# A change to a kernel

A Trainium2 kernel in raw Bass. Each change is traced through the code before it is run; then its result is given, and at the end why.

## The inputs

From the reference program:

~~~python
D_MODEL = 1024
BATCH = 1
SEQ = 512
DEPTH = 1
CHUNK = 64
N_META = 16
Q_BLOCK = 128
ATT_HEADS = 8
ATT_HEAD_DIM = 64
ATT_WIDTH = ATT_HEADS * ATT_HEAD_DIM
SSM_WIDTH = 512
SSM_GROUP = 16
SSM_GROUPS = SSM_WIDTH // SSM_GROUP
SSM_STATE = 64
N_BRANCHES = 2
IN_COLS = 3 * ATT_WIDTH + ATT_HEADS + SSM_WIDTH + N_BRANCHES * D_MODEL
SPLIT_IDX = [ATT_WIDTH, 2 * ATT_WIDTH, 3 * ATT_WIDTH, 3 * ATT_WIDTH + ATT_HEADS,
             3 * ATT_WIDTH + ATT_HEADS + SSM_WIDTH]
PEER_HEADS = 8
N_KEYS = 128
N_EXPERTS = N_KEYS * N_KEYS
PEER_TOPK = 16
KEY_DIM = 256
HALF_KEY = KEY_DIM // 2
RMS_EPS = 1e-6
NEG_INF = -1e30
kernel_name = "hybrid_fox_s5_peer_block"
~~~

The reference program's inputs, by name, type and shape:

~~~text
x: float32 [1, 512, 1024]
meta_tokens: float32 [16, 1024]
mix_norm_g: float32 [1, 1024]
w_in: float32 [1, 1024, 4104]
b_forget: float32 [1, 8]
b_gate: float32 [1, 2048]
w_att_branch: float32 [1, 512, 1024]
ssm_a_re: float32 [1, 32, 64]
ssm_a_im: float32 [1, 32, 64]
ssm_log_dt: float32 [1, 32]
ssm_b_re: float32 [1, 32, 64, 16]
ssm_b_im: float32 [1, 32, 64, 16]
ssm_c_re: float32 [1, 32, 16, 64]
ssm_c_im: float32 [1, 32, 16, 64]
ssm_d: float32 [1, 32, 16]
w_glu_val: float32 [1, 512, 1024]
w_glu_gate: float32 [1, 512, 1024]
w_out: float32 [1, 1024, 1024]
ffn_norm_g: float32 [1, 1024]
w_query: float32 [1, 1024, 2048]
sub_keys: float32 [1, 8, 2, 128, 128]
expert_u: float32 [1, 16384, 1024]
expert_v: float32 [1, 16384, 1024]
out_norm_g: float32 [1024]
~~~

## The kernel

This version passes the check below. Parts that the changes do not touch are left out, as marked.

~~~python
from contextlib import ExitStack
import math
import concourse.bass as bass
from concourse import mybir
ALU = mybir.AluOpType
ACT = mybir.ActivationFunctionType
AX = mybir.AxisListType
F32 = mybir.dt.float32
BF16 = mybir.dt.bfloat16
U32 = mybir.dt.uint32
F32R = mybir.dt.float32r
P = 128
D = 1024
DC = D // P
META = 16
SEQ = 512
L = META + SEQ
TT = SEQ // P
HEADS = 8
DH = 64
AW = HEADS * DH
AC = AW // P
SW = 512
SC = SW // P
GROUPS = 32
GCH = 16
ST = 64
NT = GROUPS * ST // P
PH = 8
HK = 2 * PH
NKEY = 128
TOPK = 16
HALF = SEQ // 2
EPS = 1e-6
NEG = -1e30
X0 = 512 - META
TWO_PI_HI = 6.28125
TWO_PI_LO = 2.0 * math.pi - 6.28125
ROUND = 1.5 * 2.0 ** 23
G_WORDS = P * HALF
RING = 8
SLOT = 1024
O_COS, O_SIN = 0, NT * L
O_WOUT, O_SCORE = NT * L, 0
O_KT = 2 * NT * L
O_QT = O_KT + AC * L
O_MERGED = O_KT
O_VX = O_QT + AC * SEQ
O_VM = O_VX + TT * AW
O_ATT = O_VM + AW
O_WV = O_ATT + AC * SEQ
O_Z = O_WV
O_KEYS = O_Z + SC * SEQ
O_P = O_KEYS
O_PT = O_P + 2 * L
O_TOPK = O_KT
CAND = TOPK + 7 * 8 + 8
O_U = O_WV + DC * AW
O_SMALL = O_U + SC * L
TEMP = 6 * L + 2 * SEQ
def hybrid_program(nc, x, meta, g_mix, g_ffn, g_out, w_u, w_k, w_q, w_v, w_f, w_g, b_f, b_g, w_att, w_val,
                   w_gg, w_out, a_re, a_im, log_dt, b_re, b_im, c_re, c_im, d_skip, w_query, keys,
                   expert_u, expert_v, out):
    order = [("hn", i) for i in range(TT + 1)]
    order += [("B", 0), ("B", 1)]
    order += [("u", c) for c in range(SC)] + [("f", 0)] + [("k", c) for c in range(AC)]
    order += [("q", c) for c in range(AC)] + [("v", i) for i in range(TT + 1)]
    alone = len(order)
    units = [(j, hp) for j in range(TT) for hp in range(AC)]
    order += [("bu_re", 0), ("bu_im", 0)]
    for i in range(NT + 1):
        if i >= 1:
            j, hp = units[i - 1]
            order += [("PT", j, 2 * hp), ("PT", j, 2 * hp + 1), ("O", j, hp)]
        if i < NT:
            j, hp = units[i]
            order += [("S", j, 2 * hp), ("S", j, 2 * hp + 1)]
        if i >= 1:
            order += [("gate", i - 1)]
        if i + 1 < NT:
            order += [("bu_re", i + 1), ("bu_im", i + 1)]
# ... lines 82 to 101 left out
    with ExitStack() as ctx:
        sb = lambda name, shape, dt=F32: ctx.enter_context(nc.sbuf_tensor(name, shape, dt))
        sem = lambda name: ctx.enter_context(nc.semaphore(name))
        gate_all = sb("gate_all", [P, G_WORDS])
        chosen = sb("chosen", [P, 3, SEQ])
        cd = sb("cd", [P, 2, NT, 32])
        iota = sb("iota", [P, P])
        zerob = sb("zerob", [P, 512], BF16)
        gmix = sb("gmix", [P, DC])
        gffn = sb("gffn", [P, DC])
        bgate = sb("bgate", [P, 2 * DC])
        dsk = sb("dsk", [P, SC])
        bfg = sb("bfg", [HEADS, 1])
        wf = sb("wf", [P, DC, HEADS])
        dskip = sb("dskip", [P, SC, 32])
        st = sb("st", [P, 64])
        with ExitStack() as mixer:
            hnT = mixer.enter_context(nc.sbuf_tensor("hnT", [P, DC, L], F32))
            ring = mixer.enter_context(nc.sbuf_tensor("ring", [P, RING, SLOT], F32))
            temp = mixer.enter_context(nc.sbuf_tensor("temp", [P, TEMP], F32))
            ident = mixer.enter_context(nc.sbuf_tensor("ident", [P, P], F32))
            identb = mixer.enter_context(nc.sbuf_tensor("identb", [P, P], BF16))
            maskb = mixer.enter_context(nc.sbuf_tensor("maskb", [P, P], BF16))
# ... lines 125 to 135 left out
        hn2_dram = nc.dram_tensor("hn2_dram", [2, P, DC * HALF], F32, kind="Internal").ap()
        h1_dram = nc.dram_tensor("h1_dram", [TT, P, D], F32, kind="Internal").ap()
        pairs = [ctx.enter_context(nc.psum_tensor(f"pair{p}", [P, 1024], F32)) for p in range(4)]
        def region(off, *shape):
            n = 1
            for s in shape:
                n *= s
            v = gate_all[:, off:off + n]
            if len(shape) == 1:
                return v
            if len(shape) == 2:
                return v.rearrange("p (a b) -> p a b", a=shape[0])
            if len(shape) == 3:
                return v.rearrange("p (a b c) -> p a b c", a=shape[0], b=shape[1])
            return v.rearrange("p (a b c d) -> p a b c d", a=shape[0], b=shape[1], c=shape[2])
        ecos, esin = region(O_COS, NT, L), region(O_SIN, NT, L)
        wout = region(O_WOUT, DC, D)
        score = region(O_SCORE, HK, TT, NKEY)
        kT, qT = region(O_KT, AC, L), region(O_QT, AC, SEQ)
        merged = region(O_MERGED, DC, SEQ)
        vx, vm = region(O_VX, TT, AW), region(O_VM, AW)
        attT, wv = region(O_ATT, AC, SEQ), region(O_WV, DC, AW)
        zT, keysT = region(O_Z, SC, SEQ), region(O_KEYS, HK, NKEY)
        prob = region(O_P, 2, L)
        probT = [region(O_PT, 5, P), ring[:, 5, 0:5 * P].rearrange("p (a b) -> p a b", a=5)]
        gates = ecos[:, :, 0:SEQ]
        uT = region(O_U, SC, L)
        fgate = region(O_ATT, 2, L)
        small = region(O_SMALL, 34, NT)
        G = region(0, P, HALF)
        braw = region(O_ATT, 4, NT, GCH)
        bd = region(O_ATT + 4 * NT * GCH, 2, NT, 32)
        bprod = chosen[:, 0, :].rearrange("p (a b c) -> p a b c", a=2, b=NT)
        bT = chosen[:, 1:3, :].rearrange("p a (q s) -> p a q s", q=4)
        ptmp = ring[:, RING - 1, :]
        ncum = ring[0:HEADS, RING - 2, 0:L]
        xs = [temp[:, 6 * L + a * SEQ:6 * L + (a + 1) * SEQ] for a in range(2)]
        y_real = [[temp[:, (2 + 2 * b + a) * L:(3 + 2 * b + a) * L] for a in range(2)] for b in range(2)]
        gout = cd[:].rearrange("p a b c -> p (a b c)")
        loaded = sem("params_loaded")
        x_landed = [sem(f"x_landed{i}") for i in range(2)]
        wv_landed = sem("wv_landed")
        wout_landed = sem("wout_landed")
        keys_landed = sem("keys_landed")
        ring_landed = [sem(f"ring_landed{i}") for i in range(RING)]
        psum_filled = [sem(f"psum_filled{p}") for p in range(4)]
        psum_drained = [sem(f"psum_drained{p}") for p in range(4)]
        pool_step, dve_step, act_step = sem("pool_step"), sem("dve_step"), sem("act_step")
        consts_ready = sem("consts_ready")
        squares_summed = sem("squares_summed")
        mean_ready = sem("mean_ready")
        root_ready = sem("root_ready")
        hn_ready = sem("hn_ready")
        dt_ready, mag_ready, adt_ready, angle_ready, sincos_ready = (
            sem("dt_ready"), sem("mag_ready"), sem("adt_ready"), sem("angle_ready"), sem("sincos_ready"))
        table_ready = sem("table_ready")
        bd_ready, dskip_ready = sem("bd_ready"), sem("dskip_ready")
# ... lines 193 to 239 left out
        picked = temp[:, 2048:2048 + 3 * SEQ].rearrange("p (a i h k) -> p a i h k", a=3, i=TT, h=PH)
        def vacant(eng, name):
            p, k = place[name]
            if k:
                eng.wait_ge(psum_drained[p], k)
        def filled(eng, name):
            p, k = place[name]
            eng.wait_ge(psum_filled[p], k + 1)
        def drained(eng, name):
            p, k = place[name]
            eng.wait_ge(psum_drained[p], k + 1)
        pair = lambda name: pairs[place[name][0]][:, :]
        full_sem = lambda name: psum_filled[place[name][0]]
        free_sem = lambda name: psum_drained[place[name][0]]
        wloads = [("u", c, w_u[c]) for c in range(SC)] + [("k", c, w_k[c]) for c in range(AC)]
        wloads += [("q", c, w_q[c]) for c in range(AC)] + [("gate", n, w_g[n]) for n in range(2 * DC)]
        merge_from = len(wloads)
        for c in range(DC):
            wloads += [("att", c, w_att[c]), ("gg", c, w_gg[c]), ("val", c, w_val[c])]
        query_from = len(wloads)
        wloads += [("qry", n, w_query[n]) for n in range(HK)]
        NW = 5
        wslot = {(a, b): (n % NW, 16 * (n // NW + 1)) for n, (a, b, _) in enumerate(wloads)}
        def weights(name):
            return ring[:, wslot[name][0], :].rearrange("p (k m) -> p k m", m=P)
        NLOAD = 15
        block = ctx.enter_context(nc.Block())
        @block.sync
        def _(sp):
            def load_x(n, i):
                if i == 0:
                    sp.dma_start(temp[0:META, 0:D], meta).then_inc(x_landed[n % 2], 16)
                else:
                    o = (n % 2) * D
                    sp.dma_start(temp[:, o:o + D], x[(i - 1) * P:i * P, :]).then_inc(x_landed[n % 2], 16)
            load_x(0, 0)
            load_x(1, 1)
            small_loads = [(gmix[:], g_mix), (gffn[:], g_ffn), (bgate[:], b_g), (dsk[:], d_skip), (bfg[:], b_f),
                           (wf[:], w_f), (small[:, 0, :], a_re), (small[:, 1, :], a_im), (small[:, 2, :], log_dt),
                           (braw[:, 0], b_re), (braw[:, 1], b_im), (braw[:, 2], c_re), (braw[:, 3], c_im)]
            assert len(small_loads) == 13
            for dst, src in small_loads:
                sp.dma_start(dst, src).then_inc(loaded, 16)
            def load_w(n):
                a, b, src = wloads[n]
                s = n % NW
                if n >= NW:
                    filled(sp, wloads[n - NW][:2])
                size = src.shape[1]
                sp.dma_start(ring[:, s, 0:size], src).then_inc(ring_landed[s], 16)
            for n in range(NW):
                load_w(n)
            sp.dma_start(wv, w_v).then_inc(wv_landed, 16)
            for i in range(2, TT + 1):
                sp.wait_ge(hn_ready, i - 1)
                load_x(i, i)
            for n in range(NW, merge_from + NW - 2):
                load_w(n)
            sp.wait_ge(state_ready, NT)
            sp.dma_start(wout, w_out).then_inc(wout_landed, 16)
            for n in range(merge_from + NW - 2, query_from + 4):
                load_w(n)
                if n == merge_from + NW:
                    drained(sp, ("O", TT - 1, AC - 1))
                    sp.dma_start(keysT, keys).then_inc(keys_landed, 16)
            for i in range(TT):
                if i < 2:
                    sp.wait_ge(merged_ready, DC)
                else:
                    sp.wait_ge(h1_stored, 16 * (i - 1))
                    drained(sp, ("hn2", i - 2))
                o = (i % 2) * D
                sp.dma_start(temp[:, o:o + D], x[i * P:(i + 1) * P, :]).then_inc(x_landed[i % 2], 16)
                sp.wait_ge(h1_ready, i + 1)
                sp.dma_start(h1_dram[i], temp[:, o:o + D]).then_inc(h1_stored, 16)
            for n in range(query_from + 4, len(wloads)):
                load_w(n)
# ... lines 317 to 331 left out
                def load_u(s, row, n):
                    sp.wait_ge(u_split, n + 1)
                    sp.dma_start(raw[:, s, :], expert_u[row].rearrange("a p n -> p (a n)")).then_inc(u_landed[s], 16)
                def load_v(s, row, n):
                    sp.wait_ge(v_split, n + 1)
                    sp.dma_start(raw[:, 2 + s, :], expert_v[row].rearrange("a p n -> p (a n)")).then_inc(v_landed[s], 16)
# ... lines 338 to 352 left out
        def _(pool):
            steps = [0]
            def chain(ins):
                steps[0] += 1
                ins.then_inc(pool_step, 1)
                pool.wait_ge(pool_step, steps[0])
            chain(pool.memset(ident[:], 0.0))
# ... lines 360 to 366 left out
            chain(pool.memset(zerob[:], 0.0))
            pool.memset(cd[:], 0.0).then_inc(consts_ready, 1)
            pool.memset(ecos[:, :, 0:1], 1.0)
            chain(pool.memset(esin[:, :, 0:1], 0.0))
# ... lines 371 to 448 left out
            def gate_rows(hf):
                with pool.Fori(0, HALF // 16) as it:
                    for b in range(4):
                        pool.wait_ge(oh1_marked, it * 4 + b + 1 + hf * (HALF // 4))
                        gate = chosen[:, 2, bass.ds(it * 16 + b * 4 + hf * HALF, 4)].unsqueeze(2).to_broadcast([P, 4, P])
                        pool.tensor_tensor(oh1[:, b], oh1[:, b], gate, ALU.mult).then_inc(oh1_ready, 1)
# ... lines 455 to 461 left out
                if hf == 0:
                    gate_rows(1)
                for i in range(2):
                    pool.wait_ge(out_ready, hf * 2 + i + 1)
                    pool.dma_start(out[(hf * 2 + i) * P:(hf * 2 + i + 1) * P, :], h1s[:, i]).then_inc(out_stored, 16)
            pool.wait_ge(out_stored, 16 * TT)
        @block.tensor
        def _(pe):
            pe.wait_ge(consts_ready, 1)
            pe.wait_ge(loaded, 13 * 16)
            def transposes(name, i, src, rows):
                vacant(pe, name)
                for c in range(DC):
                    mm = pe.transpose(pair(name)[:, c * P:c * P + rows], src[0:rows, c * P:(c + 1) * P], ident[0:rows, 0:rows])
                mm.then_inc(full_sem(name), 1)
            for i in range(TT + 1):
                pe.wait_ge(hn_ready, i + 1)
                o = 2 * D + (i % 2) * D
                transposes(("hn", i), i, temp[:, o:o + D], META if i == 0 else P)
            pe.wait_ge(bd_ready, 1)
            for a in range(2):
                vacant(pe, ("B", a))
                for q in range(4):
                    mm = pe.transpose(pair(("B", a))[:, q * P:(q + 1) * P],
                                      bd[:, a, 4 * q:4 * q + 4, :].rearrange("p a b -> p (a b)"), ident[:])
                mm.then_inc(full_sem(("B", a)), 1)
            for i in range(TT + 1):
                drained(pe, ("hn", i))
            def project(name, rhs, kc, cols):
                vacant(pe, name)
                s, v = wslot[name]
                pe.wait_ge(ring_landed[s], v)
                w = weights(name)
                for (dst, lo, hi) in cols:
                    for c in range(kc):
                        mm = pe.matmul(pair(name)[:, dst:dst + hi - lo], w[:, c, :], rhs[:, c, lo:hi],
                                       start=(c == 0), stop=(c == kc - 1))
                mm.then_inc(full_sem(name), 1)
            both = [(X0, 0, META), (512, META, L)]
            for c in range(SC):
                project(("u", c), hnT, DC, both)
            vacant(pe, ("f", 0))
            for dst, lo, hi in both:
                for c in range(DC):
                    mm = pe.matmul(pair(("f", 0))[0:HEADS, dst:dst + hi - lo], wf[:, c, :], hnT[:, c, lo:hi],
                                   start=(c == 0), stop=(c == DC - 1))
            mm.then_inc(full_sem(("f", 0)), 1)
            for c in range(AC):
                project(("k", c), hnT, DC, both)
            for c in range(AC):
                project(("q", c), hnT, DC, [(0, META, L)])
            pe.wait_ge(wv_landed, 16)
            for i in range(TT + 1):
                vacant(pe, ("v", i))
                lo, n = (0, META) if i == 0 else (META + (i - 1) * P, P)
                for c in range(DC):
                    mm = pe.matmul(pair(("v", i))[0:n, 0:AW], hnT[:, c, lo:lo + n], wv[:, c, :],
                                   start=(c == 0), stop=(c == DC - 1))
                mm.then_inc(full_sem(("v", i)), 1)
            for a in range(2):
                drained(pe, ("B", a))
# ... lines 523 to 525 left out
            def b_times_u(i):
                q = 32 * (i % 4)
                for a, kind in enumerate(("bu_re", "bu_im")):
                    name = (kind, i)
                    vacant(pe, name)
                    for dst, lo, hi in both:
                        mm = pe.matmul(pair(name)[:, dst:dst + hi - lo], bT[q:q + 32, a, i // 4, :],
                                       uT[q:q + 32, i // 4, lo:hi], start=True, stop=True)
                    mm.then_inc(full_sem(name), 1)
            def c_times_x(i):
                name = ("y", i)
                vacant(pe, name)
                q = 32 * (i % 4)
                y = pair(name)[q:q + 32, 0:SEQ]
                pe.matmul(y, dskip[q:q + 32, i // 4, :], uT[q:q + 32, i // 4, META:L], start=True, stop=False)
                pe.wait_ge(state_ready, i + 1)
                pe.matmul(y, cd[:, 0, i, :], xs[0], start=False, stop=False)
                pe.matmul(y, cd[:, 1, i, :], xs[1], start=False, stop=True).then_inc(full_sem(name), 1)
            def logits(j, hp):
                keys_x = (j + 1) * P
                for h in (2 * hp, 2 * hp + 1):
# ... lines 547 to 551 left out
                    S = pair(name)
# ... lines 553 to 556 left out
                    pe.matmul(S[:, 512 + keys_x - P:512 + keys_x], identb[:], maskb[:], start=False, stop=True)\
                      .then_inc(full_sem(name), 1)
            def times_v(j, hp):
                for h in (2 * hp, 2 * hp + 1):
# ... lines 561 to 564 left out
                    for s in range(j + 1):
                        mm = pe.transpose(pair(name)[:, s * P:(s + 1) * P],
                                          prob[:, h % 2, META + s * P:META + (s + 1) * P], ident[:])
                    mm.then_inc(full_sem(name), 1)
                o = ("O", j, hp)
                vacant(pe, o)
                for h in (2 * hp, 2 * hp + 1):
# ... lines 572 to 574 left out
                    O = pair(o)[b:b + 64, 0:P]
                    pe.matmul(O, vm[0:META, h * DH:(h + 1) * DH], pT[0:META, 4, :], start=True, stop=False)
                    for s in range(j + 1):
                        mm = pe.matmul(O, vx[:, s, h * DH:(h + 1) * DH], pT[:, s, :], start=False, stop=(s == j))
                mm.then_inc(full_sem(o), 1)
            pe.wait_ge(ncum_ready, 1)
            for c in range(AC):
# ... lines 582 to 599 left out
            for hp in range(AC):
                drained(pe, ("O", TT - 1, hp))
            pe.wait_ge(z_ready, SC)
            for c in range(DC):
                project(("att", c), attT, AC, t_cols)
# ... lines 605 to 608 left out
            for i in range(TT + 1):
                if i < TT:
                    name = ("wout", i)
                    vacant(pe, name)
                    for hf in range(2):
                        for c in range(DC):
                            mm = pe.matmul(pair(name)[:, hf * 512:(hf + 1) * 512], merged[:, c, i * P:(i + 1) * P],
                                           wout[:, c, hf * 512:(hf + 1) * 512], start=(c == 0), stop=(c == DC - 1))
                    mm.then_inc(full_sem(name), 1)
                if i >= 1:
                    pe.wait_ge(hn_ready, TT + 1 + i)
                    o = 2 * D + ((i - 1) % 2) * D
                    transposes(("hn2", i - 1), i - 1, temp[:, o:o + D], P)
# ... lines 622 to 624 left out
            for n in range(HK + 1):
                if n < HK:
                    project(("qry", n), hnT, DC, t_cols)
                if n >= 1:
# ... lines 629 to 632 left out
                    for i in range(TT):
                        mm = pe.matmul(pair(name)[:, i * P:(i + 1) * P], temp[:, o + i * P:o + (i + 1) * P],
                                       keysT[:, n - 1, :], start=True, stop=True)
                    mm.then_inc(full_sem(name), 1)
            pe.sem_inc(onehot_free, 4)
            pe.sem_inc(u_product, 2)
            pe.sem_inc(v_product, 2)
            pe.wait_ge(chosen_ready, 1)
            for a in range(3):
                name = ("idx", a)
                vacant(pe, name)
                for i in range(TT):
                    mm = pe.transpose(pair(name)[:, i * P:(i + 1) * P],
                                      picked[:, a, i].rearrange("p h k -> p (h k)"), ident[:])
                mm.then_inc(full_sem(name), 1)
            for p in range(4):
                pe.wait_ge(psum_drained[p], held[p])
            def open_and_close(start):
                for p in range(2):
                    for b in range(2):
                        mm = pe.matmul(pairs[p][:, b * 512:(b + 1) * 512], zerob[:, 0:P], zerob[:], start=start,
                                       stop=not start, skip_group_check=True)
                return mm
            for hf in range(2):
                half = hf * P
                def u_part(s, n):
                    pe.wait_ge(u_hi_ready, n + half + 1)
                    out_a = pairs[2 + s][:, 0:HALF]
                    for c in range(DC):
                        for k, b in enumerate((hn_hi, hn_lo)):
                            pe.matmul(out_a, u_hi[:, s, c * P:(c + 1) * P], b[:, c, :], start=(c == 0 and k == 0), stop=False)
                    pe.wait_ge(u_split, n + half + 3)
                    for c in range(DC):
                        mm = pe.matmul(out_a, u_lo[:, c * P:(c + 1) * P], hn_hi[:, c, :], start=False, stop=(c == DC - 1))
                    mm.then_inc(u_product, 1)
                def v_part(s, n):
                    pe.wait_ge(v_hi_ready, (n + half) * 2 + 2)
                    pe.wait_ge(w_ready, n + half + 2)
                    for w, v in ((w_hi, v_hi), (w_lo, v_hi), (w_hi, v_lo)):
                        if v is v_lo:
                            pe.wait_ge(v_split, n + half + 3)
                        for i in range(2):
                            for b in range(2):
                                mm = pe.matmul(pairs[i][:, b * 512:(b + 1) * 512], w[:, s, i * P:(i + 1) * P],
                                               v[:, b * 512:(b + 1) * 512], start=False, stop=False,
                                               skip_group_check=True)
                    mm.then_inc(v_product, 1)
                with pe.Fori(0, HALF // 16) as it:
                    for s in range(4):
# ... lines 682 to 685 left out
                        for t in range(4):
                            mm = pe.matmul(pairs[2 + s // 2][:, (s % 2) * 512 + t * P:(s % 2) * 512 + (t + 1) * P],
                                           oh2[s][:, t].bitcast(F32), oh1[:, s, t], start=True, stop=True)
                        mm.then_inc(onehot_free, 1)
                pe.wait_ge(gmat_free, 4 + (hf + 1) * HALF // 4)
                if hf:
# ... lines 692 to 706 left out
        def _(ac):
            def final(g):
                ac.wait_ge(h2_ready, g + 1)
                ac.activation(pairs[g % 2][:, :], h1s[:, g % 2], ACT.Square, accum_out=st[:, 9 + g:10 + g]).then_inc(acc_drained, 1)
                ac.wait_ge(acc_drained, g + 1)
                ac.activation(st[:, 25 + g:26 + g], st[:, 9 + g:10 + g], ACT.Sqrt, bias=epsc,
                              scale=1.0 / D).then_inc(root_ready, 1)
            def rms(tile, src, rows, junk):
                ac.activation(junk, src, ACT.Square, accum_out=st[0:rows, tile:tile + 1]).then_inc(act_step, 1)
                steps[0] += 1
                ac.wait_ge(act_step, steps[0])
                ac.activation(st[0:rows, 16 + tile:17 + tile], st[0:rows, tile:tile + 1], ACT.Sqrt,
                              bias=epsc[0:rows, :], scale=1.0 / D).then_inc(root_ready, 1)
            steps = [0]
            ac.wait_ge(dve_consts, 1)
            ac.wait_ge(loaded, 13 * 16)
            ac.activation(small[:, 3, :], small[:, 2, :], ACT.Exp).then_inc(dt_ready, 1)
            ac.wait_ge(adt_ready, 1)
            ac.activation(small[:, 5, :], small[:, 4, :], ACT.Exp).then_inc(mag_ready, 1)
            ac.wait_ge(angle_ready, 1)
            ac.activation(small[:, 11, :], small[:, 8, :], ACT.Sin)
            ac.activation(small[:, 10, :], small[:, 9, :], ACT.Sin).then_inc(sincos_ready, 1)
            for i in range(TT + 1):
                rows = META if i == 0 else P
                ac.wait_ge(x_landed[i % 2], 16 * (i // 2 + 1))
                if i >= 2:
                    filled(ac, ("hn", i - 2))
                o = (i % 2) * D
                rms(i, temp[0:rows, o:o + D], rows, temp[0:rows, 2 * D + o:3 * D + o])
            def evac(name, dst, cols, scale=1.0, rows=P):
                filled(ac, name)
                ac.activation(dst, pair(name)[0:rows, cols[0]:cols[1]], ACT.Copy, scale=scale).then_inc(free_sem(name), 1)
            ac.wait_ge(bd_ready, 1)
            for a in range(2):
                evac(("B", a), bT[:, a].rearrange("p q s -> p (q s)"), (0, 512))
            for c in range(SC):
                evac(("u", c), uT[:, c, :], (X0, X0 + L))
            ac.wait_ge(f_shifted, 1)
            ac.activation(fgate[0:HEADS, 1, :], fgate[0:HEADS, 1, :], ACT.Exp).then_inc(act_step, 1)
            steps[0] += 1
            ac.wait_ge(act_step, steps[0])
            ac.activation(fgate[0:HEADS, 1, :], fgate[0:HEADS, 1, :], ACT.Ln, bias=1.0).then_inc(f_logged, 1)
            for c in range(AC):
                evac(("k", c), kT[:, c, :], (X0, X0 + L))
            for c in range(AC):
                evac(("q", c), qT[:, c, :], (0, SEQ), scale=DH ** -0.5)
            evac(("v", 0), vm[0:META, :], (0, AW), rows=META)
            for i in range(1, TT + 1):
                evac(("v", i), vx[:, i - 1, :], (0, AW))
            for i in range(NT + 1):
                if i >= 1:
                    j, hp = units[i - 1]
                    for h in (2 * hp, 2 * hp + 1):
# ... lines 760 to 764 left out
                        ac.activation(probT[h % 2][:, 0:j + 1, :].rearrange("p a b -> p (a b)"),
                                      pair(name)[:, 0:(j + 1) * P], ACT.Copy).then_inc(free_sem(name), 1)
                    evac(("O", j, hp), attT[:, hp, j * P:(j + 1) * P], (0, P))
                if i < NT:
                    j, hp = units[i]
                    n = META + (j + 1) * P
                    for h in (2 * hp, 2 * hp + 1):
# ... lines 772 to 774 left out
                        ac.activation(prob[:, h % 2, 0:n], pair(name)[:, X0:X0 + n], ACT.Exp,
                                      bias=negmax[:, h % 2:h % 2 + 1],
                                      accum_out=rowsum[:, h % 2:h % 2 + 1]).then_inc(free_sem(name), 1)
                if i >= 1:
                    ac.wait_ge(state_ready, i)
                    evac(("gate", i - 1), gates[:, i - 1, :], (0, SEQ))
                    name, q, c = ("y", i - 1), 32 * ((i - 1) % 4), (i - 1) // 4
                    filled(ac, name)
                    ac.activation(zT[q:q + 32, c, :], pair(name)[q:q + 32, 0:SEQ], ACT.Copy).then_inc(free_sem(name), 1)
            for i in range(NT - 4, NT):
                drained(ac, ("y", i))
# ... lines 786 to 789 left out
            for c in range(DC):
                for n in (c, DC + c):
                    ac.activation(gates[:, n, :], gates[:, n, :], ACT.Sigmoid, bias=bgate[:, n:n + 1]).then_inc(gate_sig, 1)
                if c >= 2:
                    ac.wait_ge(merged_ready, c - 1)
                name, base = ("gg", c), (c % 2) * 1024
                filled(ac, name)
                ac.activation(temp[:, base:base + 512], pair(name)[:, 0:SEQ], ACT.Sigmoid).then_inc(free_sem(name), 1)
            for i in range(TT):
                ac.wait_ge(h1_ready, i + 1)
# ... lines 800 to 830 left out
                def round_u(s, n, k):
                    ac.wait_ge(u_landed[s], k * 16 + hf * P * 8)
                    ac.wait_ge(u_product, n + half + 1)
                    ac.activation(u_hi[:, s, :], raw[:, s, :], ACT.Copy).then_inc(u_hi_ready, 1)
                def round_v(s, n, k):
                    ac.wait_ge(v_landed[s], k * 16 + hf * P * 8)
                    ac.wait_ge(v_product, n + half + 2)
                    for b in range(2):
                        ac.activation(v_hi[:, b * 512:(b + 1) * 512], raw[:, 2 + s, b * 512:(b + 1) * 512],
                                      ACT.Copy).then_inc(v_hi_ready, 1)
                def gelu(s, n):
                    ac.wait_ge(u_product, n + half + 3)
                    ac.wait_ge(w_full, n + half + 1)
                    ac.activation(act[:, s, :], pairs[2 + s][:, 0:HALF], ACT.Gelu).then_inc(gelu_done, 1)
# ... lines 845 to 868 left out
        def _(dve):
            steps = [0]
            def chain(ins):
                steps[0] += 1
                ins.then_inc(dve_step, 1)
                dve.wait_ge(dve_step, steps[0])
            def mul(out, a, b):
                return dve.tensor_tensor(out, a, b, ALU.mult)
            dve.memset(bd.rearrange("p a n c -> p (a n c)"), 0.0)
            dve.memset(epsc, EPS).then_inc(dve_consts, 1)
            dve.wait_ge(dve_consts, 1)
            dve.wait_ge(loaded, 13 * 16)
            S = lambda k: small[:, k, :]
            are, aim, dt, adt, mag, th, kk, ang, cosarg, cosv, sinv = (S(0), S(1), S(3), S(4), S(5), S(6), S(7), S(8),
                                                                      S(9), S(10), S(11))
            abr, abi, numr, den, tm, rden, cr, ci = S(12), S(13), S(14), S(15), S(16), S(17), S(18), S(19)
            dve.wait_ge(dt_ready, 1)
            mul(adt, are, dt).then_inc(adt_ready, 1)
            chain(mul(th, aim, dt))
            chain(dve.tensor_scalar(kk, th, 1.0 / (2 * math.pi), ROUND, ALU.mult, ALU.add))
            chain(dve.tensor_scalar(kk, kk, -ROUND, None, ALU.add))
            chain(dve.scalar_tensor_tensor(out=ang, in0=kk, scalar=-TWO_PI_HI, in1=th, op0=ALU.mult, op1=ALU.add))
            chain(dve.scalar_tensor_tensor(out=ang, in0=kk, scalar=-TWO_PI_LO, in1=ang, op0=ALU.mult, op1=ALU.add))
            chain(dve.tensor_scalar(ang, ang, 3.1415925, -3.1415925, ALU.min, ALU.max))
            chain(dve.scalar_tensor_tensor(out=cosarg, in0=ang, scalar=-1.0, in1=ang, op0=ALU.mult, op1=ALU.min))
            dve.tensor_scalar(cosarg, cosarg, math.pi / 2, None, ALU.add).then_inc(angle_ready, 1)
            dve.wait_ge(sincos_ready, 1)
            dve.wait_ge(mag_ready, 1)
# ... lines 897 to 913 left out
            for a, (p, q, op) in enumerate((((crb, 0), (cib, 1), ALU.subtract), ((crb, 1), (cib, 0), ALU.add))):
                mul(bprod[:, 0], braw[:, p[1]], p[0])
                chain(mul(bprod[:, 1], braw[:, q[1]], q[0]))
                dve.tensor_tensor(bd[0:64, a, :, 0:GCH], bprod[0:64, 0], bprod[0:64, 1], op)
                ins = dve.tensor_tensor(bd[64:P, a, :, GCH:32], bprod[64:P, 0], bprod[64:P, 1], op)
                chain(ins) if a == 0 else ins.then_inc(bd_ready, 1)
            dve.wait_ge(consts_ready, 1)
            for c in range(SC):
                for b in range(4):
                    r = slice(32 * b, 32 * b + 32)
                    ins = dve.tensor_scalar(dskip[r, c, :], ident[r, 32 * b:32 * b + 32], dsk[r, c:c + 1], None, ALU.mult)
            ins.then_inc(dskip_ready, 1)
            for g in range(2):
                r = slice(64 * g, 64 * g + 64)
                dve.tensor_copy(cd[r, 0, :, GCH * g:GCH * (g + 1)], braw[r, 2])
                dve.tensor_scalar(cd[r, 1, :, GCH * g:GCH * (g + 1)], braw[r, 3], -1.0, None, ALU.mult)
            def normalise(tile, src, dst, rows):
                dve.wait_ge(root_ready, tile + 1)
                chain(dve.reciprocal(st[0:rows, 32 + tile:33 + tile], st[0:rows, 16 + tile:17 + tile]))
                dve.tensor_scalar(dst, src, st[0:rows, 32 + tile:33 + tile], None, ALU.mult).then_inc(hn_ready, 1)
            def to_features(name, dst, rows, gain):
                filled(dve, name)
                mul(dst, pair(name).rearrange("p (c t) -> p c t", c=DC)[:, :, 0:rows],
                    gain[:, :].unsqueeze(2).to_broadcast([P, DC, rows])).then_inc(free_sem(name), 1)
            for i in range(TT + 1):
                rows = META if i == 0 else P
                o = (i % 2) * D
                normalise(i, temp[0:rows, o:o + D], temp[0:rows, 2 * D + o:3 * D + o], rows)
                lo = 0 if i == 0 else META + (i - 1) * P
                to_features(("hn", i), hnT[:, :, lo:lo + rows], rows, gmix)
            fx, fe = fgate[0:HEADS, 0, :], fgate[0:HEADS, 1, :]
            name = ("f", 0)
            filled(dve, name)
            dve.tensor_scalar(fx, pair(name)[0:HEADS, X0:X0 + L], bfg[:, 0:1], None, ALU.add).then_inc(free_sem(name), 1)
            drained(dve, name)
            dve.scalar_tensor_tensor(out=fe, in0=fx, scalar=-1.0, in1=fx, op0=ALU.mult, op1=ALU.min).then_inc(f_shifted, 1)
            dve.wait_ge(f_logged, 1)
            chain(dve.scalar_tensor_tensor(out=fe, in0=fx, scalar=0.0, in1=fe, op0=ALU.min, op1=ALU.subtract))
            chain(dve.tensor_scalar(fe, fe, -1.0, None, ALU.mult))
            chain(dve.memset(fx, 0.0))
            dve.tensor_tensor_scan(ncum, fe, fx, 0.0, ALU.add, ALU.add).then_inc(ncum_ready, 1)
            dve.wait_ge(table_ready, 1)
            m1, m3 = temp[:, 0:L], temp[:, L:2 * L]
            def recur(i):
                c, s = ecos[:, i, :], esin[:, i, :]
# ... lines 959 to 964 left out
                mul(m1, bre, c)
                mul(yi, bre, s).then_inc(free_sem(re), 1)
                filled(dve, im)
                mul(yr, bim, s)
                mul(m3, bim, c).then_inc(free_sem(im), 1)
                drained(dve, re)
                drained(dve, im)
# ... lines 972 to 990 left out
            for c in range(DC):
                b = (c % 2) * 1024
                gg, t = temp[:, b:b + 512], temp[:, b + 512:b + 1024]
                name = ("att", c)
                filled(dve, name)
                dve.wait_ge(gate_sig, 2 * (c + 1))
                mul(merged[:, c, :], pair(name)[:, 0:SEQ], gates[:, c, :]).then_inc(free_sem(name), 1)
                name = ("val", c)
                filled(dve, name)
                drained(dve, ("gg", c))
                mul(t, pair(name)[:, 0:SEQ], gg).then_inc(free_sem(name), 1)
                drained(dve, name)
                chain(mul(t, t, gates[:, DC + c, :]))
                drained(dve, ("att", c))
                dve.tensor_tensor(merged[:, c, :], merged[:, c, :], t, ALU.add).then_inc(merged_ready, 1)
            for i in range(TT):
                name, o = ("wout", i), (i % 2) * D
                filled(dve, name)
                dve.wait_ge(x_landed[i % 2], 16 * ((TT + 2 - i % 2) // 2 + i // 2 + 1))
                h = temp[:, o:o + D]
                dve.tensor_tensor(h, h, pair(name), ALU.add).then_inc(h1_ready, 1)
                dve.wait_ge(h1_ready, i + 1)
                dve.engine_nop().then_inc(free_sem(name), 1)
                normalise(TT + 1 + i, h, temp[:, 2 * D + o:3 * D + o], P)
                to_features(("hn2", i), hnT[:, :, i * P:(i + 1) * P], P, gffn)
            def top16(lists):
                for vals, idx, src, scratch in lists:
                    ins = dve.max(vals[:, 0:8], src)
                chain(ins)
                for vals, idx, src, scratch in lists:
                    dve.max_index(idx[:, 0:8], vals[:, 0:8], src)
                    ins = dve.match_replace(scratch, vals[:, 0:8], src, -3.0e38)
                chain(ins)
                for vals, idx, src, scratch in lists:
# ... lines 1025 to 1029 left out
            def sum_picks(h, lists=2):
                for a in range(lists):
                    dve.wait_ge(pick_done, 2 * h + a + 1)
                    chain(dve.tensor_reduce(picked[:, a, :, h, :], pick[a][:, :, :, 0:8], AX.X, ALU.add))
            which = iota[:, 0:TOPK].unsqueeze(1).to_broadcast([P, TT * TOPK, TOPK])
            def key_lists(n):
                drained(dve, ("sc", n))
                chain(top16([(topv[:, n, i, :], topi[:, n, i, :], score[:, n, i, :], work[:, i]) for i in range(TT)]))
# ... lines 1038 to 1066 left out
            def split_tokens(hf):
                dve.wait_ge(hn2_hi, hf + 1)
                dve.tensor_tensor(hn_lo[:], hn_raw, hn_hi[:].bitcast(F32), ALU.subtract).then_inc(hn2_split, 1)
# ... lines 1070 to 1084 left out
            def add_residual(g):
                dve.wait_ge(h1_landed[g % 2], 16 * (g // 2 + 1))
                dve.wait_ge(acc_ready, g // 2 + 1)
                h = h1s[:, g % 2]
                dve.tensor_tensor(h, h, pairs[g % 2][:, :], ALU.add).then_inc(h2_ready, 1)
            def final(g):
                h = h1s[:, g % 2]
                dve.wait_ge(root_ready, 10 + g)
                chain(dve.reciprocal(st[:, 41 + g:42 + g], st[:, 25 + g:26 + g]))
                dve.scalar_tensor_tensor(out=h, in0=h, scalar=st[:, 41 + g:42 + g], in1=gout, op0=ALU.mult,
                                         op1=ALU.mult).then_inc(out_ready, 1)
# ... lines 1096 to 1098 left out
            for hf in range(2):
                half = hf * P
                def split_u(s, n):
                    dve.wait_ge(u_hi_ready, n + half + 1)
                    dve.wait_ge(u_product, n + half + 2)
                    dve.tensor_tensor(u_lo[:], raw[:, s, :], u_hi[:, s, :].bitcast(F32), ALU.subtract).then_inc(u_split, 1)
# ... lines 1105 to 1122 left out
                def split_v(s, n):
                    for b in range(2):
                        c = slice(b * 512, (b + 1) * 512)
                        dve.wait_ge(v_hi_ready, (n + half) * 2 + 1 + b)
                        ins = dve.tensor_tensor(v_lo[:, c], raw[:, 2 + s, c], v_hi[:, c].bitcast(F32), ALU.subtract)
                    ins.then_inc(v_split, 1)
                def weigh(s, n, row):
                    dve.wait_ge(gelu_done, n + half + 2)
                    dve.wait_ge(w_ready, n + half + 1)
                    dve.tensor_tensor(wfull[:], act[:, s, :], G[:, row, :].rearrange("p a t -> p (a t)"), ALU.mult)\
                       .then_inc(w_full, 1)
                    dve.wait_ge(w_full, n + half + 3)
                    dve.wait_ge(v_product, n + half + 1)
                    dve.tensor_copy(w_hi[:, s, :], wfull[:]).then_inc(w_rounded, 1)
                    dve.wait_ge(w_rounded, n + half + 1)
                    dve.tensor_tensor(w_lo[:, s, :], wfull[:], w_hi[:, s, :].bitcast(F32), ALU.subtract).then_inc(w_ready, 1)
# ... lines 1139 to 1153 left out
def kernel(**inputs):
# ... lines 1155 to 1158 left out
    def chunks(w):
        k, n = w.shape
        return w.reshape(k // P, P, n // P, P).transpose(2, 1, 0, 3).reshape(n // P, P, k)
    def rows(w):
        return w.reshape(w.shape[0] // P, P, -1).transpose(1, 0, 2)
    def states(w):
        return np.moveaxis(w.reshape((NT, 2 * ST) + w.shape[2:]), 1, 0)
# ... lines 1166 to 1189 left out
    for name, v in data.items():
        v = np.ascontiguousarray(v)
        arrays[f"in_{name}"] = v
        args.append(nc.dram_tensor(f"in_{name}", v.shape, mybir.dt.from_np(v.dtype), kind="ExternalInput").ap())
    args.append(nc.dram_tensor("out", (SEQ, D), F32, kind="ExternalOutput").ap())
# ... lines 1195 to 1198 left out
~~~

## The check

Each version is built for the chip and then run in the instruction-level simulator with its race detector on. The run must end, and the outputs must be finite and agree with the reference within bounds. A version can fail by a data race, a semaphore race, a deadlock, NaN or inf, wrong values, a read of memory that it has not written, or a refusal by the build. The simulator fills memory that was never written with NaN and refuses most reads of bytes that still belong to an earlier tile.

## Change 1, to the kernel above

~~~diff
--- before.py
+++ after.py
@@ -39,6 +39,7 @@
 ROUND = 1.5 * 2.0 ** 23
 G_WORDS = P * HALF
 RING = 8
+SMALL_LOADS = 12
 SLOT = 1024
 O_COS, O_SIN = 0, NT * L
 O_WOUT, O_SCORE = NT * L, 0
@@ -62,8 +63,7 @@
                    w_gg, w_out, a_re, a_im, log_dt, b_re, b_im, c_re, c_im, d_skip, w_query, keys,
                    expert_u, expert_v, out):
     order = [("hn", i) for i in range(TT + 1)]
-    order += [("B", 0), ("B", 1)]
-    order += [("u", c) for c in range(SC)] + [("f", 0)] + [("k", c) for c in range(AC)]
+    order += [("u", c) for c in range(SC)] + [("B", 0), ("B", 1), ("f", 0)] + [("k", c) for c in range(AC)]
     order += [("q", c) for c in range(AC)] + [("v", i) for i in range(TT + 1)]
     alone = len(order)
     units = [(j, hp) for j in range(TT) for hp in range(AC)]
@@ -163,6 +163,7 @@
         fgate = region(O_ATT, 2, L)
         small = region(O_SMALL, 34, NT)
         G = region(0, P, HALF)
+        x_first = region(O_KT, TT + 1, D)
         braw = region(O_ATT, 4, NT, GCH)
         bd = region(O_ATT + 4 * NT * GCH, 2, NT, 32)
         bprod = chosen[:, 0, :].rearrange("p (a b c) -> p a b c", a=2, b=NT)
@@ -173,6 +174,7 @@
         y_real = [[temp[:, (2 + 2 * b + a) * L:(3 + 2 * b + a) * L] for a in range(2)] for b in range(2)]
         gout = cd[:].rearrange("p a b c -> p (a b c)")
         loaded = sem("params_loaded")
+        gmix_landed, first_landed = sem("gmix_landed"), [sem(f"first_landed{i}") for i in range(TT + 1)]
         x_landed = [sem(f"x_landed{i}") for i in range(2)]
         wv_landed = sem("wv_landed")
         wout_landed = sem("wout_landed")
@@ -266,18 +268,14 @@
         block = ctx.enter_context(nc.Block())
         @block.sync
         def _(sp):
-            def load_x(n, i):
-                if i == 0:
-                    sp.dma_start(temp[0:META, 0:D], meta).then_inc(x_landed[n % 2], 16)
-                else:
-                    o = (n % 2) * D
-                    sp.dma_start(temp[:, o:o + D], x[(i - 1) * P:i * P, :]).then_inc(x_landed[n % 2], 16)
-            load_x(0, 0)
-            load_x(1, 1)
-            small_loads = [(gmix[:], g_mix), (gffn[:], g_ffn), (bgate[:], b_g), (dsk[:], d_skip), (bfg[:], b_f),
+            sp.dma_start(gmix[:], g_mix).then_inc(gmix_landed, 16)
+            sp.dma_start(x_first[0:META, 0, :], meta).then_inc(first_landed[0], 16)
+            for i in range(1, TT + 1):
+                sp.dma_start(x_first[:, i, :], x[(i - 1) * P:i * P, :]).then_inc(first_landed[i], 16)
+            small_loads = [(gffn[:], g_ffn), (bgate[:], b_g), (dsk[:], d_skip), (bfg[:], b_f),
                            (wf[:], w_f), (small[:, 0, :], a_re), (small[:, 1, :], a_im), (small[:, 2, :], log_dt),
                            (braw[:, 0], b_re), (braw[:, 1], b_im), (braw[:, 2], c_re), (braw[:, 3], c_im)]
-            assert len(small_loads) == 13
+            assert len(small_loads) == SMALL_LOADS
             for dst, src in small_loads:
                 sp.dma_start(dst, src).then_inc(loaded, 16)
             def load_w(n):
@@ -290,9 +288,6 @@
             for n in range(NW):
                 load_w(n)
             sp.dma_start(wv, w_v).then_inc(wv_landed, 16)
-            for i in range(2, TT + 1):
-                sp.wait_ge(hn_ready, i - 1)
-                load_x(i, i)
             for n in range(NW, merge_from + NW - 2):
                 load_w(n)
             sp.wait_ge(state_ready, NT)
@@ -468,7 +463,6 @@
         @block.tensor
         def _(pe):
             pe.wait_ge(consts_ready, 1)
-            pe.wait_ge(loaded, 13 * 16)
             def transposes(name, i, src, rows):
                 vacant(pe, name)
                 for c in range(DC):
@@ -478,13 +472,6 @@
                 pe.wait_ge(hn_ready, i + 1)
                 o = 2 * D + (i % 2) * D
                 transposes(("hn", i), i, temp[:, o:o + D], META if i == 0 else P)
-            pe.wait_ge(bd_ready, 1)
-            for a in range(2):
-                vacant(pe, ("B", a))
-                for q in range(4):
-                    mm = pe.transpose(pair(("B", a))[:, q * P:(q + 1) * P],
-                                      bd[:, a, 4 * q:4 * q + 4, :].rearrange("p a b -> p (a b)"), ident[:])
-                mm.then_inc(full_sem(("B", a)), 1)
             for i in range(TT + 1):
                 drained(pe, ("hn", i))
             def project(name, rhs, kc, cols):
@@ -500,6 +487,14 @@
             both = [(X0, 0, META), (512, META, L)]
             for c in range(SC):
                 project(("u", c), hnT, DC, both)
+            pe.wait_ge(bd_ready, 1)
+            for a in range(2):
+                vacant(pe, ("B", a))
+                for q in range(4):
+                    mm = pe.transpose(pair(("B", a))[:, q * P:(q + 1) * P],
+                                      bd[:, a, 4 * q:4 * q + 4, :].rearrange("p a b -> p (a b)"), ident[:])
+                mm.then_inc(full_sem(("B", a)), 1)
+            pe.wait_ge(loaded, 16 * SMALL_LOADS)
             vacant(pe, ("f", 0))
             for dst, lo, hi in both:
                 for c in range(DC):
@@ -719,28 +714,25 @@
                               bias=epsc[0:rows, :], scale=1.0 / D).then_inc(root_ready, 1)
             steps = [0]
             ac.wait_ge(dve_consts, 1)
-            ac.wait_ge(loaded, 13 * 16)
+            for i in range(TT + 1):
+                rows = META if i == 0 else P
+                ac.wait_ge(first_landed[i], 16)
+                rms(i, x_first[0:rows, i, :], rows, temp[0:rows, 0:D])
+            ac.wait_ge(loaded, 16 * SMALL_LOADS)
             ac.activation(small[:, 3, :], small[:, 2, :], ACT.Exp).then_inc(dt_ready, 1)
             ac.wait_ge(adt_ready, 1)
             ac.activation(small[:, 5, :], small[:, 4, :], ACT.Exp).then_inc(mag_ready, 1)
             ac.wait_ge(angle_ready, 1)
             ac.activation(small[:, 11, :], small[:, 8, :], ACT.Sin)
             ac.activation(small[:, 10, :], small[:, 9, :], ACT.Sin).then_inc(sincos_ready, 1)
-            for i in range(TT + 1):
-                rows = META if i == 0 else P
-                ac.wait_ge(x_landed[i % 2], 16 * (i // 2 + 1))
-                if i >= 2:
-                    filled(ac, ("hn", i - 2))
-                o = (i % 2) * D
-                rms(i, temp[0:rows, o:o + D], rows, temp[0:rows, 2 * D + o:3 * D + o])
             def evac(name, dst, cols, scale=1.0, rows=P):
                 filled(ac, name)
                 ac.activation(dst, pair(name)[0:rows, cols[0]:cols[1]], ACT.Copy, scale=scale).then_inc(free_sem(name), 1)
+            for c in range(SC):
+                evac(("u", c), uT[:, c, :], (X0, X0 + L))
             ac.wait_ge(bd_ready, 1)
             for a in range(2):
                 evac(("B", a), bT[:, a].rearrange("p q s -> p (q s)"), (0, 512))
-            for c in range(SC):
-                evac(("u", c), uT[:, c, :], (X0, X0 + L))
             ac.wait_ge(f_shifted, 1)
             ac.activation(fgate[0:HEADS, 1, :], fgate[0:HEADS, 1, :], ACT.Exp).then_inc(act_step, 1)
             steps[0] += 1
@@ -877,7 +869,25 @@
             dve.memset(bd.rearrange("p a n c -> p (a n c)"), 0.0)
             dve.memset(epsc, EPS).then_inc(dve_consts, 1)
             dve.wait_ge(dve_consts, 1)
-            dve.wait_ge(loaded, 13 * 16)
+            def normalise(tile, src, dst, rows):
+                dve.wait_ge(root_ready, tile + 1)
+                chain(dve.reciprocal(st[0:rows, 32 + tile:33 + tile], st[0:rows, 16 + tile:17 + tile]))
+                dve.tensor_scalar(dst, src, st[0:rows, 32 + tile:33 + tile], None, ALU.mult).then_inc(hn_ready, 1)
+            def to_features(name, dst, rows, gain):
+                filled(dve, name)
+                mul(dst, pair(name).rearrange("p (c t) -> p c t", c=DC)[:, :, 0:rows],
+                    gain[:, :].unsqueeze(2).to_broadcast([P, DC, rows])).then_inc(free_sem(name), 1)
+            dve.wait_ge(gmix_landed, 16)
+            for i in range(TT + 2):
+                if i <= TT:
+                    rows = META if i == 0 else P
+                    o = 2 * D + (i % 2) * D
+                    normalise(i, x_first[0:rows, i, :], temp[0:rows, o:o + D], rows)
+                if i >= 1:
+                    rows = META if i == 1 else P
+                    lo = 0 if i == 1 else META + (i - 2) * P
+                    to_features(("hn", i - 1), hnT[:, :, lo:lo + rows], rows, gmix)
+            dve.wait_ge(loaded, 16 * SMALL_LOADS)
             S = lambda k: small[:, k, :]
             are, aim, dt, adt, mag, th, kk, ang, cosarg, cosv, sinv = (S(0), S(1), S(3), S(4), S(5), S(6), S(7), S(8),
                                                                       S(9), S(10), S(11))
@@ -926,21 +936,8 @@
             for g in range(2):
                 r = slice(64 * g, 64 * g + 64)
                 dve.tensor_copy(cd[r, 0, :, GCH * g:GCH * (g + 1)], braw[r, 2])
-                dve.tensor_scalar(cd[r, 1, :, GCH * g:GCH * (g + 1)], braw[r, 3], -1.0, None, ALU.mult)
-            def normalise(tile, src, dst, rows):
-                dve.wait_ge(root_ready, tile + 1)
-                chain(dve.reciprocal(st[0:rows, 32 + tile:33 + tile], st[0:rows, 16 + tile:17 + tile]))
-                dve.tensor_scalar(dst, src, st[0:rows, 32 + tile:33 + tile], None, ALU.mult).then_inc(hn_ready, 1)
-            def to_features(name, dst, rows, gain):
-                filled(dve, name)
-                mul(dst, pair(name).rearrange("p (c t) -> p c t", c=DC)[:, :, 0:rows],
-                    gain[:, :].unsqueeze(2).to_broadcast([P, DC, rows])).then_inc(free_sem(name), 1)
-            for i in range(TT + 1):
-                rows = META if i == 0 else P
-                o = (i % 2) * D
-                normalise(i, temp[0:rows, o:o + D], temp[0:rows, 2 * D + o:3 * D + o], rows)
-                lo = 0 if i == 0 else META + (i - 1) * P
-                to_features(("hn", i), hnT[:, :, lo:lo + rows], rows, gmix)
+                ins = dve.tensor_scalar(cd[r, 1, :, GCH * g:GCH * (g + 1)], braw[r, 3], -1.0, None, ALU.mult)
+            chain(ins)
             fx, fe = fgate[0:HEADS, 0, :], fgate[0:HEADS, 1, :]
             name = ("f", 0)
             filled(dve, name)
@@ -1006,7 +1003,7 @@
             for i in range(TT):
                 name, o = ("wout", i), (i % 2) * D
                 filled(dve, name)
-                dve.wait_ge(x_landed[i % 2], 16 * ((TT + 2 - i % 2) // 2 + i // 2 + 1))
+                dve.wait_ge(x_landed[i % 2], 16 * (i // 2 + 1))
                 h = temp[:, o:o + D]
                 dve.tensor_tensor(h, h, pair(name), ALU.add).then_inc(h1_ready, 1)
                 dve.wait_ge(h1_ready, i + 1)
~~~

### Trace

1. Hunks in order.
 - New constant `SMALL_LOADS = 12`.
 - `order` puts `("B",0)`, `("B",1)` after the four `u` entries.
 - New view `x_first` at `O_KT`; new semaphores `gmix_landed` and `first_landed[0..4]`.
 - SP loads gmix and all five x tiles at once, then 12 small loads; `load_x` is gone.
 - PE loses its `loaded` wait at the top, does B after u, and waits on `loaded` before f.
 - ACT runs the five `rms` calls first with junk in `temp[0:rows, 0:D]`, and evacuates u before B.
 - DVE runs normalise and `to_features` first, pipelined by one; `chain(ins)` follows the cd writes.
 - The wout phase waits for `x_landed` at `16*(i//2+1)`.

2. Place of `x_first`. O_KT = 2·16·528 = 16896; O_QT = 19008; O_VX = 21056; O_VM = 23104; O_ATT = 23616; O_WV = 25664; O_U = 29760; O_SMALL = 31872. `x_first` takes 5·1024 words, so 16896..22016: all of kT and qT and part of vx. It stays below braw (23616..24640), bd (24640..25664), wv, uT and small. The SP loads therefore do not meet the DVE memset of bd, nor the Pool memsets of ecos/esin below 16896.

3. When are those bytes overwritten? ACT evacuates k into kT after `filled(ac, ("k", c))`. PE issues k after `for i in range(TT + 1): drained(pe, ("hn", i))`. Each such drain is posted by a DVE `to_features` whose PSUM input came from a transpose that waited for `hn_ready` ≥ i+1, which is the completion of the last DVE read of tile i. ACT's own read of tile i finished before its `act_step` wait. Writes to kT, qT and vx are all later.

4. Landing of x. Tile i has its own semaphore with one DMA: ACT waits `first_landed[i]` ≥ 16. DVE never waits on it directly, but waits `root_ready` ≥ tile+1, which ACT increments after that wait. Tile 0 touches only 16 rows in load, Square, normalise and transpose, so no unwritten row is read.

5. Double buffer in temp. DVE writes at 2048 + (i%2)·1024. Trip 0: normalise 0 into 2048. Trip 1: normalise 1 into 3072, then features 0, waiting `filled(hn,0)`. Trip 2: normalise 2 into 2048; were the transposes of tile 0 complete? Yes, by the wait of trip 1. Trip 4: slot 2048 again, and tile 2 was filled in trip 3. Trip 5: only features 4, lo = 16+3·128 = 400, columns 400..528. PE reads `2 * D + (i % 2) * D`, the same offset. The largest word is 4096, and TEMP = 4192. ACT's junk at 0..1024 is disjoint, and successive Squares are separated by the `act_step` wait. DVE's later `m1` at temp 0..528 follows its `root_ready` waits.

6. gmix. Its dedicated semaphore is waited by DVE before the loop. PE now starts with `consts_ready` only; ident comes from a Pool chain before that increment. The u weights use `ring_landed`. `wf` is first read after `loaded` ≥ 192.

7. Small loads counted: gffn, bgate, dsk, bfg, wf, three small, four braw, total 12, or 192 at full. ACT, DVE and PE wait for 192, before `small`, before braw/dsk/bfg, and before wf. Could a Pool wait for the old 13·16 remain? No printed Pool line has one; the lines left out cannot settle it, so nothing is claimed there.

8. PSUM order. PE's program order is hn 0..4, u 0..3, B 0..1, f, k, which equals the new `order`. The mapping to pairs is left out. Under any mapping built from list position, use k of a pair waits for k drains before filling, so increments by ACT and DVE on one drain semaphore are separated by a fill. ACT's evacuations go u, B, then k in the same sequence, with f drained by DVE between.

9. Is there a cycle? ACT: five rms need only DMA and `dve_consts`. DVE: the loop needs roots and PE transposes. PE: transposes need `hn_ready`, and vacancy of hn 4 needs DVE's earlier features. Trip 1 of DVE waits for `filled(hn,0)`, which needs only `hn_ready` 1, so no hold arises. Then ACT does Exp, waits `adt_ready`, which DVE posts after its loop and `dt_ready`; then mag, angle, sincos follow as before. PE meanwhile runs u; those needing a vacated pair need hn drains, or, at a narrower mapping, u drains that ACT makes after sincos. DVE reaches `bd_ready` without needing u or B. ACT evacuates u, then B; PE fills B after `bd_ready`, then f. DVE waits for f, posts `f_shifted`, and ACT moves on. No cycle closes. SP's weight loads wait on `filled` of u entries, which are reached.

10. bd against fgate. fgate spans 23616..24672 on partitions 0..7, overlapping braw and 32 words of bd. With B now transposed late, can DVE write fgate while PE still reads bd? DVE first writes fx after `filled(("f",0))`. PE issues f after both B transposes, and the Trainium skill's TensorE page states that MATMULs complete in program order, so the f increment covers the B reads. braw is read last by the cd writes, and the new `chain(ins)` precedes the fgate writes. ACT touches fgate only after `f_shifted`.

11. cd and the removed separation. The hn loop used to stand between the cd writes and later use; now `chain(ins)` waits for the last cd write. PE reads cd after `state_ready`, posted after the recurrence work. Pool's memset of cd precedes `consts_ready`, which DVE still awaits before dskip and cd.

12. Step counters. The `chain` calls in normalise are moved, but each adds one and waits for its own number in DVE program order, so every value stays exact. ACT's `steps` likewise reach 5 after rms and 6 at the gate Exp. `root_ready` and `hn_ready` totals stay 5 before the second phase, so `TT + 1 + i` holds.

13. The wout phase. SP issues x tiles 0..3 on `x_landed[i%2]`, now unused before. DVE wait: i=0 → 16, i=1 → 16, i=2 → 32, i=3 → 32. Before the next load on a semaphore SP waits `h1_stored` and the hn2 drain, so one transfer is in flight per semaphore. Tiles 0 and 1 overwrite temp only after `merged_ready` ≥ 8, far beyond the early uses.

14. Weighing. The riskiest access is `x_first` lying over kT, qT and vx, closed by PE's `drained(pe, ("hn", i))` before any projection. The late bd read under fgate is closed by `filled(dve, name)` for f. Every new wait has a matching increment. What remains is unseen Pool code and the unseen pair mapping. The forecast is that it passes.

Verdict before the run: it passes the check (chance of passing: 89 in 100).

### Result

The version passed the check.

## Why change 1 passed

A near version failed with a data race:

~~~text
RaceCondition: Single-core race (core 0)
WRITE(gate_all) without proper synchronization with prior op READ(gate_all) which is DVE instruction #66, but this WRITE is only synchronized with DVE instructions through #49.
Prior Instruction I-4321 : DVE TensorCopy out=[dt.float32@cd_set:[[1024, 64], [32, 16], [1, 16]]] in=[dt.float32@gate_all_set+24128:[[32768, 64], [1, 256]]] 
[cut]
~~~

From that version to this one:

~~~diff
--- before.py
+++ after.py
@@ -937,5 +937,6 @@
                 r = slice(64 * g, 64 * g + 64)
                 dve.tensor_copy(cd[r, 0, :, GCH * g:GCH * (g + 1)], braw[r, 2])
-                dve.tensor_scalar(cd[r, 1, :, GCH * g:GCH * (g + 1)], braw[r, 3], -1.0, None, ALU.mult)
+                ins = dve.tensor_scalar(cd[r, 1, :, GCH * g:GCH * (g + 1)], braw[r, 3], -1.0, None, ALU.mult)
+            chain(ins)
             fx, fe = fgate[0:HEADS, 0, :], fgate[0:HEADS, 1, :]
             name = ("f", 0)
~~~

`fgate` and `braw` both start at `O_ATT` = 23616. `braw[:, 2]` occupies words 24128..24384 and `braw[:, 3]` 24384..24640. `fx` covers 23616..24144 and `fe` 24144..24672, on partitions 0..7. The cd copies must therefore finish reading `braw` before the f stage writes.

In the passing kernel the normalise and `to_features` loop stood between them, and its `chain` waits covered the copies. The change moves that loop ahead, so `chain(ins)` after the last cd write now supplies the order.

The near version lacks it. Its message names a DVE TensorCopy reading `gate_all` at 24128 on 64 partitions: `dve.tensor_copy(cd[r, 0, ...], braw[r, 2])` for g = 0. The numbers fit the code: the last `bd` operation posts `bd_ready`, 16 dskip operations follow, and the copy is the 17th, so #49 + 17 = #66. PE waits for `bd_ready` before f, so `filled(dve, name)` probably orders DVE only through #49. The unnamed WRITE is likely the `fx` tensor_scalar, which shares words 24128..24144 with the copy.

The deciding rule is from the message: a WRITE needs synchronization with a prior READ of the same bytes, even when, as is likely here, both are on DVE. The ordering itself is read from the code.

On a chip. No chip run of this version is shown, and a pass in the simulator leaves that open.

The trace in hindsight. The forecast was right. Step 10 decided it: "braw is read last by the cd writes, and the new `chain(ins)` precedes the fgate writes." Step 11 adds the loop that used to separate them. Step 14 ranks `x_first` as the riskiest access and does not name this one, although step 10 had closed it. Step 7 left possible Pool waits open and step 8 left the pair mapping open; the pass settles both for the simulator only. Step 11 rests partly on the left-out recurrence for `state_ready`.

To carry over. When a block with completion waits is moved away from between a read and a later write of an aliased region, check whether those waits were the only ordering, even when both accesses are on the Vector engine.
